# A change to a kernel

A Trainium2 kernel in raw Bass. Each change is traced through the code before it is run; then its result is given, and at the end why.

## The inputs

From the reference program:

~~~python
D_MODEL = 1024
BATCH = 1
SEQ = 256
DEPTH = 2
HEAD_DIM = 64
H_GDN = (3 * D_MODEL) // (8 * HEAD_DIM)
H_MOBA = D_MODEL // (4 * HEAD_DIM)
H_MLSTM = D_MODEL // HEAD_DIM - H_GDN - H_MOBA
W_GDN = H_GDN * HEAD_DIM
W_MOBA = H_MOBA * HEAD_DIM
W_MLSTM = H_MLSTM * HEAD_DIM
MIX_WIDTH = W_GDN + W_MOBA + W_MLSTM
CONV_WIDTH = 4
GDN_CHUNK = 64
MLSTM_CHUNK = 64
MOBA_BLOCK = 256
MOBA_TOPK = 3
MOBA_Q_BLOCK = 128
D_FF = 2816
N_SUB = 3
ALPHA = (2 * DEPTH) ** 0.25
BETA_INIT = (8 * DEPTH) ** -0.25
ADA_INIT = 0.1
LN_EPS = 1e-5
NORM_EPS = 1e-6
IN_SIZES = [3 * W_GDN, H_GDN, H_GDN, W_GDN,
            3 * W_MOBA,
            2 * W_MLSTM, W_MLSTM, H_MLSTM, H_MLSTM, W_MLSTM]
IN_SPLITS = [int(s) for s in np.cumsum(IN_SIZES)[:-1]]
D_IN = int(sum(IN_SIZES))
GRID_W = 64
CTX_LEN = 256
N_MIXERS = 4
Q_BLOCK = 128
ROPE_BASE = 10000.0
EPS = 1e-6
F32 = jnp.float32
MLA_HEADS = 16
MLA_Q_RANK = 384
MLA_KV_RANK = 256
MLA_NOPE = 64
MLA_ROPE = 32
MLA_V = 64
GLA_HEADS = 4
def setup_inputs(seed=0):
    out = dict(first_inputs(seed))
    for name, value in second_inputs(seed + 1).items():
        if name != "x":
            out[name + "_2"] = value
    return out
def setup_inputs(seed=0):
    import zlib
    import numpy as np
    out = dict(_drawn_inputs(seed))
    spreads = {}
    factors = {'ada_b': 3.015,
     'gdn_norm': 8.0,
     'mlstm_i_bias': 8.0,
     'mlstm_norm': 7.971,
     'ada_b_2': 2.808,
     'norm_g_2': 2.798,
     'mla_q_norm_2': 8.0,
     'mla_w_uq_2': 3.043,
     'mla_kv_norm_2': 8.0,
     'gla_b_gf_2': 7.374,
     'gla_b_gb_2': 8.0,
     'gla_o_norm_2': 5.885}
    for name, (base, spread) in spreads.items():
        noise = np.random.default_rng([zlib.crc32(name.encode()), seed]).standard_normal(out[name].shape)
        drawn = base * np.exp(spread * noise) if base else spread * noise
        out[name] = __import__('jax').numpy.asarray(drawn.astype(out[name].dtype))
    for name, factor in factors.items():
        out[name] = (out[name] * factor).astype(out[name].dtype)
    return out
~~~

## The kernel

This version passes the check below. Parts that the changes do not touch are left out, as marked.

~~~python
from contextlib import ExitStack
import numpy as np
import concourse.bass as bass
from concourse import mybir
ALU = mybir.AluOpType
ACT = mybir.ActivationFunctionType
AX = mybir.AxisListType
F32 = mybir.dt.float32
F32R = mybir.dt.float32r
P = 128
T = 256
D = 1024
# ... lines 13 to 24 left out
MLA_H, MLA_DK = 16, 96
# ... lines 26 to 43 left out
COLS = {}
_at = 0
for _name, _n in [("c", 8), ("c2", 16), ("ada_b", 144), ("ada_b2", 48), ("ln_g", 48), ("ln_b", 48),
# ... lines 47 to 54 left out
for _name, _n in [("ident", 128), ("ones", 256), ("blk", 128), ("pairs64", 6 * 64), ("halves", 448),
# ... lines 56 to 64 left out
        self.semaphore, self.found, self.count = semaphore, found, 0
# ... lines 66 to 70 left out
def build(nc, stream, cols_in, tab_in, wg_in, xt_in, ct_in, out, marks):
    found, order = {}, []
    with ExitStack() as ctx:
# ... lines 74 to 92 left out
        mod = sb("mod", [P, 2, 48])
# ... lines 94 to 104 left out
        PS = ctx.enter_context(nc.psum_tensor("ps", [P, 8, 512], F32))
        tensor_done, scalar_done = sem("tensor_done"), sem("scalar_done")
        vector_done, gpsimd_done = sem("vector_done"), sem("gpsimd_done")
# ... lines 108 to 113 left out
        def step(*key):
            return marks[key][1] if marks else 1
# ... lines 116 to 121 left out
        def bank(b, lo=0, hi=512):
            return PS[:, b, lo:hi]
# ... lines 124 to 127 left out
        def table(name, lo=0, n=None):
            a, m = TAB[name]
            return tab[:, a + lo:a + lo + (m - lo if n is None else n)]
        def col(name, i=0, n=1):
            a, _ = COLS[name]
            return cols[:, a + i:a + i + n]
        def tiles(ap, n):
            return ap.rearrange("p (t n) -> p t n", n=n)
        def over(ap, k):
            return ap.unsqueeze(1).to_broadcast([ap.shape[0], k, ap.shape[1]])
        def each(ap, n):
            return ap.unsqueeze(2).to_broadcast([ap.shape[0], ap.shape[1], n])
        wg = table("rope")[0:48, :]
        ident = table("ident")
        ones = table("ones", 0, 128)
        blk = table("blk")
# ... lines 144 to 196 left out
        k_rot, q_rot = table("neg_t"), table("neg_q")
# ... lines 198 to 210 left out
        a_qd = [a_b[d][0] for d in range(2)]
        a_kq = W(1024, 2048)
        a_e = [W(13312 + 2048 * i, 2048) for i in range(2)]
        a_kd, a_kdt = [W(18944 + 1024 * d, 1024) for d in range(2)], [W(20992 + 1024 * d, 1024) for d in range(2)]
        a_o, a_sq = W(13312, 2048), W(15360, 2048)
        a_y = tiles(W(7168, 2048), 256)
        a_rs = tab[:, TAB["neg_t"][0]:TAB["neg_t"][0] + 1024]
        a_end, a_tot = small[:, 40:44], small[:, 44:48]
        def tree_bank(li):
# ... lines 220 to 225 stand in the diff
            return GATE + p // 2 if m in SPLIT_MODS and p % 2 and p < 8 else None
        def is_late(m, ch):
            return m in SPLIT_MODS and ch >= GATE
        def by_rows(m, ch):
            return m == 0 and ch < GATE
# ... lines 231 to 237 stand in the diff
            if is_late(m, ch):
                return tiles(W(7168, 512), 256)
# ... lines 240 to 248 stand in the diff
            if in_slot(m, ch):
                return ring[:, found["chunk_no", "ada", m, ch][1] % RING, 0:256]
            return mod_acc(m, ch)[:, 2 * i]
        def mod_prod(m, ch):
            return ring[:, found["chunk_no", "ada", m, ch][1] % RING, :]
        block = ctx.enter_context(nc.Block())
        @block.tensor
        def _(eng):
            done = Steps(tensor_done, found)
            last = [None]
# ... lines 259 to 264 stand in the diff
                if parity:
                    last[0].then_inc(tensor_done, 1)
                    done.named()
                    eng.wait_ge(tensor_done, done.count)
            def take(*tag):
                held[0] = n = len(order)
                found[("chunk_no",) + tag] = ("", n)
                order.append(tag)
                eng.wait_ge(landed[n % RING], loads(n))
# ... lines 274 to 285 left out
            def leave(*tag):
                found[("chunk_no",) + tag] = ("", len(order))
                order.append(tag)
            def mod_cols(m, ch):
                eng.wait_ge(*step_of("modsum", m, ch))
                n = 1 if m < 6 else 2
                if ch == 0 and m:
                    eng.wait_ge(vector_done, step("mod", m - 1))
                late = 32 if is_late(m, ch) else 0
                for t in range(2):
                    for i in range(n):
                        c = (2 * ch + t) * n + i + late
                        mm(bank(7, c, c + 1), mod_sum(m, ch, i)[:, P * t:P * t + P], ones[:, 0:1], True, True)
                last[0].then_inc(tensor_done, 1)
                done.named("modcol", m, ch)
                if in_slot(m, ch):
                    found["chunk", found["chunk_no", "ada", m, ch][1]] = found["modcol", m, ch]
                if ch == 11:
                    found["modps", m] = found["modcol", m, ch]
            def ffn(l, f):
# ... lines 306 to 312 left out
                for p in range(12):
                    if p < FT // 2:
                        for j in (2 * p, 2 * p + 1):
# ... lines 316 to 341 left out
                            if j % 2 == 0 and late_ada(m, p):
                                leave("ada", m, late_ada(m, p))
                    if p >= 1:
# ... lines 345 to 359 left out
                                for i in range(2):
                                    if t == 0:
                                        eng.wait_ge(vector_done, step("h", m, 2 * p - 2 + i))
                                    down(i, t)
                                if t % 2 and t < KT - 1:
                                    last[0].then_inc(tensor_done, 1)
                                    done.named("accb", m, t // 2)
                        j = 2 * p - 1
# ... lines 368 to 378 stand in the diff
                    eng.wait_ge(scalar_done, step("sqc"))
                    for t in range(KT):
                        mm(bank(6, 0, 256), ones, sq_c[:, t], t == 0, t == KT - 1)
                    last[0].then_inc(tensor_done, 1)
                    done.named("ms2c")
                for t in range(KT):
                    eng.wait_ge(vector_done, step("res", m, t))
# ... lines 386 to 398 stand in the diff
                def head(ap, h, c=None):
                    a = ap[64 * (h % 2):64 * (h % 2) + 64, h // 2, :]
                    return a if c is None else a[:, P * c:P * c + P]
                def half(o, h):
                    return o[64 * (h % 2):64 * (h % 2) + 64, :]
                def project(o, w, ch, t, first=False):
                    for k in range(KT):
                        if first:
# ... lines 407 to 411 left out
                def weights(i, ch):
                    w = tiles(take("win", l, ch), 256)
                    if i in MIXER_ADA:
                        leave("ada", m + 1, MIXER_ADA[i])
                    return w
                held_w = [None, None]
                def part(name):
# ... lines 419 to 423 left out
                    if s in MOD_AT:
                        mod_cols(m + 1, MOD_AT[s])
                    elif s - 2 in MOD_AT and MOD_AT[s - 2] == GATE - 1:
                        eng.wait_ge(vector_done, step("mod", m + 1))
                    if kind == "p":
                        ch, t = [int(x) for x in what.split(".")]
                        if t == 0:
                            held_w[:] = [weights(6 + WIN_LATER.index(ch), ch), held[0]]
# ... lines 432 to 437 left out
                    elif kind == "q":
                        ch, o = int(what), beside(s, 256)
                        w = weights(6 + WIN_LATER.index(ch), ch)
# ... lines 441 to 464 left out
                    elif kind == "lm":
                        p = int(what)
                        for h in (2 * p, 2 * p + 1):
                            mm(half(beside(s, 256), h), each(ident[:, ROW_I + h:ROW_I + h + 1], 64)[:, 0, :], r_nm, True, True, free=True)
                    elif kind == "lb":
                        h = int(what)
                        mm(beside(s, 256), each(ident[:, ROW_I + h:ROW_I + h + 1], 128)[:, 0, :], r_max, True, True)
# ... lines 472 to 477 left out
                    else:
# ... lines 479 to 481 left out
                        for n in range(2):
                            for st in range(2):
                                for h in pair:
                                    o = half(bank(0, 256 * n, 256 * n + 256), h)
                                    lhs = ones[:, 0:64] if n else vt[:, st, 256 + 64 * h:256 + 64 * h + 64]
# ... lines 487 to 498 left out
                for i, ch in enumerate(WIN_FIRST):
# ... lines 500 to 504 left out
                    if i == 2:
                        mod_cols(m + 1, 0)
                    if i == 4:
# ... lines 508 to 514 left out
                        mod_cols(m + 1, 1)
# ... lines 516 to 522 left out
                for t in range(3):
                    mm(banks(4, 1536)[:, 256 * t:256 * t + 256],
                       table("pair", P * t, P)[ROW_B:ROW_B + 32, :], r_beta[ROW_B:ROW_B + 32, :], True, True)
                row_tile(1)
                for t in range(3):
                    mm(banks(4, 1536)[:, 768 + 256 * t:1024 + 256 * t],
                       table("pair", P * t, P)[0:32, :], r_cs[0:32, :], True, True)
# ... lines 530 to 533 left out
                for h in range(6):
                    mm(banks(1, 1536)[:, 256 * h:256 * h + 256], each(ident[0:32, h:h + 1], 128)[:, 0, :], r_cs[0:32, :], True, True)
# ... lines 536 to 617 left out
                def tt(h, c):
                    return g_tt[:, P * (2 * h + c):P * (2 * h + c) + P]
# ... lines 620 to 700 left out
            def mla():
# ... lines 702 to 708 left out
                            eng.wait_ge(scalar_done, step("xx6", k))
                        o = bank(n % 6) if cs == slice(0, 512) else bank(n % 6, cs.start, cs.stop)
                        mm(o, w[:, k, P * (n % 2):P * (n % 2) + P], xa[:, k, cs], k == 0, k == KT - 1)
                def ended(n):
                    if n % 2:
                        release()
                        found["in2", m, n] = found["chunk", held[0]]
                    else:
                        last[0].then_inc(tensor_done, 1)
# ... lines 718 to 724 stand in the diff
                        for k in range(2):
                            at = 256 * (g % 2) + P * i
                            mm(b, w[:, k, at:at + P], cq[:, 3 + k, :], k == 0, k == 1)
                    else:
                        for t in range(2):
                            for k in range(2):
                                at = P * (2 * i - 4 + t)
                                mm(b[:, 256 * t:256 * t + 256], cq[:, 3 + k, at:at + P], w[:, k, 512 + 256 * (g % 2):768 + 256 * (g % 2)], k == 0, k == 1)
                    if g % 2 and i == 3:
# ... lines 734 to 746 left out
                def queries(h):
# ... lines 748 to 751 left out
                    if h:
                        eng.wait_ge(vector_done, step("q_read", h - 1))
# ... lines 754 to 762 left out
                def scores(h):
                    eng.wait_ge(vector_done, step("q_read", h))
# ... lines 765 to 812 left out
                for i in range(2):
                    w = tiles(take("mla_in", i), 256)
                    early.append((w, held[0]))
                    ada(i)
                    for n in (2 * i, 2 * i + 1):
                        unit(n, w, CS)
                    if i == 0:
                        for t in range(KT):
                            eng.wait_ge(*step_of("sqx", t // 4))
# ... lines 822 to 834 stand in the diff
                    if i < 6:
                        ada(i)
                    if i == 5:
                        next_keys(0)
                    for n in (2 * i, 2 * i + 1):
                        if n >= 6:
                            eng.wait_ge(*step_of("in2_read", m, n - 6))
                        unit(n, w, slice(0, 512))
                        held[0] = mine
                        ended(n)
                        if n == 5:
                            for t in range(3):
                                eng.wait_ge(scalar_done, step("cqsq", t))
                                mm(bank(6), ones, tiles(cq_sq, 512)[:, t], t == 0, t == 2)
                            last[0].then_inc(tensor_done, 1)
                            done.named("cqsum", 0)
                        if n == 6:
                            eng.wait_ge(vector_done, step("cqe", 0))
                            for t in range(3, 5):
                                eng.wait_ge(scalar_done, step("cqsq", t))
                                mm(bank(6), ones, tiles(cq_sq, 512)[:, t], t == 3, t == 4)
                            last[0].then_inc(tensor_done, 1)
                            done.named("cqsum", 1)
                        if n >= 10:
                            if n == 10:
                                eng.wait_ge(vector_done, step("cqe", 1))
                                eng.wait_ge(vector_done, step("cqn", m))
                            else:
# ... lines 863 to 869 stand in the diff
                for n in range(8, 14):
                    eng.wait_ge(*step_of("in2_read", m, n))
                eng.wait_ge(vector_done, step("mod", 7))
                eng.wait_ge(scalar_done, step("k_rope"))
                def first_terms(lo, hi):
                    if lo == 0:
                        state["out_no"] = take_both("wout2", 0, 0)
                        eng.wait_ge(vector_done, step("olow", 0))
                        eng.wait_ge(vector_done, step("q_read", MLA_H - 1))
# ... lines 879 to 885 left out
                for h in range(MLA_H + 1):
                    if h < MLA_H:
# ... lines 888 to 892 left out
                    if h + 2 < MLA_H:
# ... lines 894 to 905 left out
                def next_sums(first):
                    for t in (first, first + 1):
                        eng.wait_ge(scalar_done, step("sq7", t))
                        mm(bank(6), ones, tiles(sq2, 512)[:, t], t == 0, t == KT - 1, free=True)
                for ch in range(4):
# ... lines 911 to 916 left out
                    for t in range(2):
# ... lines 918 to 922 left out
                            eng.wait_ge(vector_done, step("res2", m, n - 4))
                        at = slice(P * t, P * t + P)
                        for k in range(KT if n else 0):
                            mm(bank(b), hi[:, k, at], heads_hi(k), k == 0, False, free=True)
                            mm(bank(b), lo[:, k, at], heads_hi(k), False, False, free=True)
                            mm(bank(b), hi[:, k, at], whi_xa[:, k, :], False, k == KT - 1, free=True)
                        if t == 0:
                            last[0].then_inc(tensor_done, 1)
# ... lines 931 to 941 stand in the diff
                def where(u):
                    if u < 10:
                        return u % 6
                    if u < 18:
                        return (u - 10) % 4
                    return {18: 4, 19: 5, 20: 6, 21: 7, 22: 6, 23: 7, 24: 6}[u]
                def freed(u):
                    before = {18: 16, 19: 17, 20: 18, 21: 19, 22: 20, 23: 21, 24: 22}
                    return before.get(u, u - 6 if u < 10 else u - 4)
# ... lines 951 to 1109 left out
                for h in range(4):
                    for dvh in range(2):
                        mm(banks(4, 1024)[:, 256 * h:256 * h + 256], ones, tiles(a_sq, 256)[:, 2 * h + dvh], dvh == 0, dvh == 1)
# ... lines 1113 to 1120 left out
                def last_sums(ch):
                    eng.wait_ge(scalar_done, step("fsq", ch))
                    for t in (2 * ch, 2 * ch + 1):
                        mm(bank(0, 0, 256), ones, tiles(ff_sq, 256)[:, t], t == 0, t == KT - 1, free=True)
# ... lines 1125 to 1151 left out
            for ch in range(GATE):
                w = tiles(take("ada", 0, ch), 256)
# ... lines 1154 to 1160 left out
                if ch:
                    mod_cols(0, ch - 1)
            mod_cols(0, GATE - 1)
# ... lines 1164 to 1173 left out
        def _(eng):
# ... lines 1175 to 1179 left out
            for n, tag in enumerate(order):
# ... lines 1181 to 1186 left out
                if n == GATE - 2:
                    eng.dma_start(res[:, :, XS], xt_in.rearrange("(k p) t -> p k t", p=P)).then_inc(tokens_in, 16)
                if n == GATE + 5:
                    eng.dma_start(tab[:, HEAD:NTAB], tab_in[:, HEAD:NTAB]).then_inc(tables_in, 16)
                if n == wg_after:
                    eng.wait_ge(vector_done, step("q_read", MLA_H - 1))
# ... lines 1193 to 1202 left out
        def _(eng):
# ... lines 1204 to 1231 left out
            def modulate():
# ... lines 1233 to 1235 left out
                highs(m, res[:, :, XS], x[:, 0:8], mod[:, 0, 0:8], range(KT))
# ... lines 1237 to 1239 left out
            def context(half):
                x = tiles(aux[:, 0, 0:32], 2)
                md = tiles(mod[:, 0, :], 2)
# ... lines 1243 to 1246 left out
            def norm(m):
                to_ffn = m < 5 and m % 3
                if m == 5:
# ... lines 1250 to 1252 left out
                    eng.wait_ge(vector_done, step("ms2ce"))
# ... lines 1254 to 1261 left out
                eng.wait_ge(vector_done, step("ve", m))
# ... lines 1263 to 1296 left out
            def mixer(l):
# ... lines 1298 to 1367 left out
                act(rcoef[:, 0:1], col("row_log", l), ACT.Exp, "rco", m).then_inc(scalar_done, 1)
# ... lines 1369 to 1423 left out
            def mla():
# ... lines 1425 to 1431 left out
                md = tiles(mod[:, 0, :], 2)
# ... lines 1433 to 1490 left out
                for h in range(MLA_H + 1):
                    if h:
                        pt_copy(h - 1)
                    if h < MLA_H:
# ... lines 1495 to 1503 left out
            def gla():
# ... lines 1505 to 1511 left out
                md = tiles(mod[:, 1, :], 2)
# ... lines 1513 to 1516 left out
                def biased(d):
                    eng.wait_ge(tensor_done, step("ga", d))
                    for t in range(4):
                        act(a_u[d][:, 512 * t:512 * t + 512], bank(4 + t), ACT.Identity, *(("gu", d) if t == 3 else ()),
                            bias=col("b_g", 4 * d + t)).then_inc(scalar_done, 1)
# ... lines 1522 to 1639 left out
            act(c_cols[:, :, 0], col("c", 0, 8), ACT.Silu).then_inc(scalar_done, 1)
            act(sc[:, 0:8], col("c", 0, 8), ACT.Silu).then_inc(scalar_done, 1)
            eng.wait_ge(scalar_done, done.count)
            act(sc[:, 8:24], col("c2", 0, 16), ACT.Silu, "sc").then_inc(scalar_done, 1)
# ... lines 1644 to 1651 left out
        def _(eng):
# ... lines 1653 to 1657 left out
            def tt(o, a, b, op, *key):
                return do(v.tensor_tensor(o, a, b, op), *key)
            def ts(o, a, s1, op0, s2=None, op1=None, *key):
                return do(v.tensor_scalar(o, a, s1, None, op0) if op1 is None else v.tensor_scalar(o, a, s1, s2, op0, op1), *key)
# ... lines 1662 to 1664 left out
                return do(v.tensor_copy(o, a), *key)
            MUL, ADD, SUB = ALU.mult, ALU.add, ALU.subtract
            def mod_part(m, ch):
                vecs = [i for i in range(1 if m < 6 else 2) if i not in by_gpsimd(m, ch)]
                if not vecs:
                    return
                n = found["chunk_no", "ada", m, ch][1]
                w = tiles(ring[:, n % RING, :], 256)
                acc = mod_acc(m, ch)
# ... lines 1674 to 1680 stand in the diff
                        c = sc[:, k:k + 1] if m < 6 else sc[:, 8 + 2 * k + i:9 + 2 * k + i]
                        a = acc[:, 2 * i + k % 2, :]
                        if k < 2:
                            ts(a, w[:, k, :], c, MUL).then_inc(vector_done, 1)
                        else:
                            eng.wait_ge(vector_done, done.count + 1 - 2 * len(vecs))
                            stt(a, w[:, k, :], c, a, MUL, ADD, *(("modacc", m, ch) if k == KT - 1 and i == vecs[-1] else ())).then_inc(vector_done, 1)
                found["chunk", n] = found["modacc", m, ch]
                pair = acc.rearrange("p (v e) n -> p v e n", e=2)
                eng.wait_ge(vector_done, done.count)
# ... lines 1691 to 1703 stand in the diff
                if m >= 2:
                    eng.wait_ge(scalar_done, step("xm_a", m - 2))
                o = mod[:, m % 2, :]
                x = aux[:, m % 2, :]
                if m in SPLIT_MODS:
                    eng.wait_ge(vector_done, done.count)
                    tt(o[:, 0:16], bank(7, 0, 16), col("ada_b", 24 * m, 16), ADD, "mod", m).then_inc(vector_done, 1)
                    eng.wait_ge(vector_done, done.count)
                    ts(x[:, 0:8], o[:, 8:16], 1.0, ADD, None, None, "aux", m).then_inc(vector_done, 1)
                elif m < 6:
                    eng.wait_ge(vector_done, done.count)
                    tt(o[:, 0:24], bank(7, 0, 24), col("ada_b", 24 * m, 24), ADD, "mod", m).then_inc(vector_done, 1)
                    eng.wait_ge(vector_done, done.count)
                    ts(x[:, 0:8], o[:, 8:16], 1.0, ADD).then_inc(vector_done, 1)
                    if m % 3 == 1:
                        eng.wait_ge(vector_done, done.count)
                        ts(x[:, 8:16], o[:, 16:24], 1.0, ADD, None, None, "aux", m).then_inc(vector_done, 1)
                    else:
                        eng.wait_ge(vector_done, done.count)
# ... lines 1723 to 1729 stand in the diff
                    tt(tiles(x[:, 0:16], 2), tiles(x[:, 0:16], 2), each(col("norm_g", 8 * (m - 6), 8), 2), MUL, "aux", m).then_inc(vector_done, 1)
            def affine(o, i, scale, bias, kts, *key):
                eng.wait_ge(vector_done, done.count)
                for t in kts:
                    ts(o[:, t], i[:, t], scale[:, t:t + 1], MUL, bias[:, t:t + 1], ADD, *(key if t == kts[-1] else ())).then_inc(vector_done, 1)
                    if key:
                        found["xmt", key[1], t] = (vector_done.name, done.count)
            def lows(m, c):
                n = of_ffn(m // 3, (m % 3) // 2, c)
# ... lines 1739 to 1746 left out
            def modulate():
                m, x = 0, aux[:, 0, :]
                affine(xa[:, :, XS], res[:, :, XS], x[:, 0:8], mod[:, 0, 0:8], range(KT), "xm_d", m)
# ... lines 1750 to 1756 left out
            def norm(m):
                g = aux[:, m % 2, 8:16]
                eng.wait_ge(tensor_done, step("accb", m, 0))
                if m in SPLIT_MODS:
                    gate(m)
# ... lines 1762 to 1767 left out
                if m == 5:
                    eng.wait_ge(tensor_done, step("ms2c"))
                    ts(rs2[:, 0:256], bank(6, 0, 256), 1.0 / D, MUL, EPS, ADD, "ms2ce").then_inc(vector_done, 1)
# ... lines 1771 to 1780 left out
                if m < 5:
                    co = aux[:, (m + 1) % 2, :]
                    eng.wait_ge(vector_done, done.count)
                    tt(co[:, 16:24], col("ln_g", 8 * m, 8), co[:, 0:8], MUL).then_inc(vector_done, 1)
                    tt(co[:, 24:32], col("ln_b", 8 * m, 8), co[:, 0:8], MUL).then_inc(vector_done, 1)
                    eng.wait_ge(vector_done, done.count)
                    tt(co[:, 24:32], co[:, 24:32], mod[:, (m + 1) % 2, 0:8], ADD).then_inc(vector_done, 1)
# ... lines 1788 to 1790 left out
                ts(ff_rstd, bank(5, 0, 256), 1.0 / D, MUL, LN_EPS, ADD, "ve", m).then_inc(vector_done, 1)
# ... lines 1792 to 1806 left out
                else:
                    affine(res[:, :, XS], cen, col("ln_g", 40, 8), col("ln_b", 40, 8), range(4, 8))
# ... lines 1809 to 1811 left out
            def ffn(l, f):
# ... lines 1813 to 1815 left out
                for c, (kind, j) in enumerate(FFN_ORDER):
                    if kind == "w13":
                        eng.wait_ge(scalar_done, step("sil", m, j))
                        eng.wait_ge(vector_done, done.count)
                        tt(ff_h, ff_sil[j % 2], bank(4 + j % 3, 256, 512), MUL, "hf", m, j).then_inc(vector_done, 1)
                        if j >= 4:
                            eng.wait_ge(tensor_done, step("down", m, j - 4))
                        eng.wait_ge(vector_done, done.count)
                        copy(hhi[:, j % 4, :], ff_h).then_inc(vector_done, 1)
                        eng.wait_ge(vector_done, done.count)
                        tt(hlo[:, j % 4, :], ff_h, hhi[:, j % 4, :].bitcast(F32), SUB, "h", m, j).then_inc(vector_done, 1)
# ... lines 1827 to 1836 stand in the diff
                at = {"n": 0}
                def conv(t, src, *key):
                    y = qkv[:, t if t < 9 else t - 7]
                    def cw(tap):
                        return col("gconv", 36 * l + 9 * tap + t) if t < 9 else col("mconv", 24 * l + 6 * tap + t - 16)
                    eng.wait_ge(vector_done, done.count)
                    ts(y, src, cw(3), MUL).then_inc(vector_done, 1)
                    for back in (1, 2):
                        eng.wait_ge(vector_done, done.count)
                        stt(y[:, back:], src[:, :T - back], cw(3 - back), y[:, back:], MUL, ADD).then_inc(vector_done, 1)
# ... lines 1847 to 1857 left out
                def part(s):
# ... lines 1859 to 1867 left out
                    elif kind == "ms":
                        h = int(what)
                        eng.wait_ge(tensor_done, step("beside", m, s))
                        stt(m_s[:, h], beside(s), QS, table("neg_q", 0, 384), MUL, ADD, *key).then_inc(vector_done, 1)
# ... lines 1872 to 1874 left out
                    elif kind == "lb":
# ... lines 1876 to 1878 left out
                        tt(l_w[:, h, 0:256], table("neg_t", 0, 256), o, SUB).then_inc(vector_done, 1)
                        tt(l_w[:, h, 256:384], table("neg_t", 256 + P, P), o[:, P:T], SUB, *key).then_inc(vector_done, 1)
# ... lines 1881 to 1901 left out
                def fill(n):
                    for s in range(at["n"], at["n"] + n):
# ... lines 1904 to 1906 left out
                        if s - 1 in MOD_AT and MOD_AT[s - 1] == GATE - 1:
# ... lines 1908 to 1910 left out
                def rows():
# ... lines 1912 to 1917 left out
                    onesrow = table("ones")
# ... lines 1919 to 1921 left out
                    ts(rkeep, r_cs[:, P - 1:P], col("row_keep"), MUL).then_inc(vector_done, 1)
# ... lines 1923 to 1942 left out
                for i, ch in enumerate(WIN_FIRST):
# ... lines 1944 to 1946 left out
                    if ch == 12:
                        ts(r_u, bank(1, 256, 512), col("row_bias", l), ADD, col("row_sign"), MUL, "proj_read", m, i).then_inc(vector_done, 1)
# ... lines 1949 to 1971 left out
                tt(tiles(g_dt, 128), tiles(banks(1, 1536), 128), over(table("neg_t", 0, 128), 12), ADD, "gb_read", m).then_inc(vector_done, 1)
# ... lines 1973 to 1984 left out
                for g in range(2):
                    sl = slice(384 * g, 384 * g + 384)
                    eng.wait_ge(vector_done, done.count)
                    tt(tiles(g_tp[:, sl], 64), tiles(g_ap[:, sl], 64), over(table("halves", 0, 64), 6), MUL).then_inc(vector_done, 1)
                    eng.wait_ge(vector_done, done.count)
                    tt(tiles(g_tp[:, sl], 64), over(table("halves", 384, 64), 6), tiles(g_tp[:, sl], 64), SUB, "t0", m, g).then_inc(vector_done, 1)
# ... lines 1991 to 1994 left out
                for li in range(1, 6):
                    mask = table("halves", 64 * li, 64)
# ... lines 1997 to 2037 left out
                stt(xa[:, 0:3, CS], tiles(o_rstd, 256), col("gdn_norm", l), zg, MUL, MUL, "oa_done", m).then_inc(vector_done, 1)
# ... lines 2039 to 2045 left out
                for t in range(3):
                    stt(xa[:, 5 + t, CS], tiles(l_h, 256)[:, t], col("ml_norm", 3 * l + t), tiles(l_rstd, 256)[:, t], MUL, MUL,
                        *(("mixed", m) if t == 2 else ())).then_inc(vector_done, 1)
                norm(m)
            def mla():
                m = 6
                rope = table("rope")
                x3 = tiles(xn2, 512)
                eng.wait_ge(tensor_done, step("ms2", m))
                ts(rs2[:, 256:512], bank(6, 256, 512), 1.0 / D, MUL, EPS, ADD, "ms2e", m).then_inc(vector_done, 1)
# ... lines 2056 to 2081 stand in the diff
                    if h > 1:
                        eng.wait_ge(tensor_done, step("s2", h - 2))
                    q = q_h[h % 2]
                    eng.wait_ge(vector_done, done.count)
                    tt(q[0:96, :], PS[0:96, 0, :], rope[0:96, :], MUL).then_inc(vector_done, 1)
                    tt(q_rot[64:96, :], PS[96:128, 0, :], rope[96:128, :], MUL).then_inc(vector_done, 1)
                    eng.wait_ge(vector_done, done.count)
                    tt(q[64:96, :], q[64:96, :], q_rot[64:96, :], ADD, "q_read", h).then_inc(vector_done, 1)
                def maxima(h):
# ... lines 2091 to 2118 left out
                def out_low(ch):
                    n = found["chunk_no", "wout2", 0, ch][1]
                    eng.wait_ge(scalar_done, step("oround", ch))
                    tt(low[:, n % RING, :], ring[:, n % RING, :], low[:, (n + 1) % RING, :].bitcast(F32), SUB, "olow", ch).then_inc(vector_done, 1)
                q_part(0)
                q_part(1)
                for h in range(MLA_H + 1):
                    if h < MLA_H:
# ... lines 2127 to 2129 left out
                    if 12 <= h < 15:
                        out_low(h - 12)
                    if h < MLA_H:
                        normalise(h)
                    if h + 2 < MLA_H:
                        q_part(h + 2)
                    if h < 12:
                        kv_copy(h // 4 + 1, h % 4)
                    if h and h % 2 == 0:
                        out_part(h // 2 - 1)
# ... lines 2140 to 2147 stand in the diff
                            stt(res[:, t, cs], PS[:, (2 + t % 4) if t else 0, cs], mod[:, 0, 32 + 2 * t + s:33 + 2 * t + s], res[:, t, cs], MUL, ADD,
                                *(("res2", m, t) if s == 0 else ())).then_inc(vector_done, 1)
            def gla():
                m = 7
                eng.wait_ge(tensor_done, step("ms2", m))
                eng.wait_ge(vector_done, done.count)
                ts(rs2[:, 0:512], bank(6), 1.0 / D, MUL, EPS, ADD, "ms2e", m).then_inc(vector_done, 1)
                eng.wait_ge(scalar_done, step("rs2", m))
                eng.wait_ge(tensor_done, step("y2", 6, 7))
                eng.wait_ge(vector_done, done.count)
                x3 = tiles(xn2, 512)
                x = tiles(aux[:, 1, 0:32], 2)
                md = tiles(mod[:, 1, :], 2)
                for t in range(KT + 1):
                    if t < KT:
                        tt(x3[:, t], res[:, t, :], rs2[:, 0:512], MUL, "xn7", t).then_inc(vector_done, 1)
                    if t:
                        eng.wait_ge(vector_done, step("xn7", t - 1))
# ... lines 2166 to 2171 stand in the diff
                ones1 = table("ones")
                def sums(d, s):
                    for h in range(4):
                        do(v.tensor_tensor_scan(a_b[d][s][:, h], ones1, a_u[d][:, 512 * h + 256 * s:512 * h + 256 * s + 256], 0.0, MUL, ADD)).then_inc(vector_done, 1)
                def backward(s):
                    eng.wait_ge(vector_done, done.count)
                    tt(a_b[1][s], a_b[1][s], tiles(a_u[1], 512)[:, :, 256 * s:256 * s + 256], SUB, *(() if s else ("cum",))).then_inc(vector_done, 1)
                for d in range(2):
                    eng.wait_ge(scalar_done, step("gln", d))
# ... lines 2181 to 2205 left out
                def gather(li):
# ... lines 2207 to 2209 left out
                    if li < 0:
                        stt(tiles(a_c, 64), tiles(b, 64), 2.0, over(table("halves", 384, 64), 8), MUL, MUL, "lev_read", li).then_inc(vector_done, 1)
                    elif li < 6:
                        tt(tiles(a_cm, 64), tiles(b, 64), over(table("pairs64", 64 * li, 64), 8), MUL, "lev_read", li).then_inc(vector_done, 1)
# ... lines 2214 to 2261 left out
                for h in range(6):
                    if h < 4:
                        tt(o4[:, h], tiles(banks(0, 2048)[:, 512 * h:512 * h + 512], 256), over(tiles(a_rs, 256)[:, h], 2), MUL, "aon", h).then_inc(vector_done, 1)
                    if 0 < h < 5:
                        eng.wait_ge(vector_done, step("aon", h - 1))
                        for dvh in range(2):
                            k = 2 * h - 2 + dvh
                            eng.wait_ge(*(step_of("in2_read", m, 17 + k) if k else step_of("gate0")))
                            stt(a_y[:, k, :], o4[:, h - 1, dvh], col("o_norm", dvh), a_gate[:, k], MUL, MUL, "aod", k).then_inc(vector_done, 1)
# ... lines 2271 to 2275 left out
                for ch in range(4):
                    eng.wait_ge(tensor_done, step("y2", m, ch))
                    for t in (2 * ch, 2 * ch + 1):
                        stt(tiles(ff_res, 256)[:, t], bank(4 + ch, 256 * (t % 2), 256 * (t % 2) + 256), mod[:, 1, 32 + 2 * t:33 + 2 * t],
# ... lines 2280 to 2285 left out
                for t in range(KT):
                    stt(tiles(ff_cen, 256)[:, t], tiles(ff_res, 256)[:, t], col("final_g", t), ff_rstd, MUL, MUL,
# ... lines 2288 to 2290 left out
            for ch in range(GATE):
                eng.wait_ge(tensor_done, step("modrow", 0, ch))
                if ch >= 2:
                    eng.wait_ge(tensor_done, step("modcol", 0, ch - 2))
# ... lines 2295 to 2305 left out
        def _(eng):
            done = Steps(gpsimd_done, found)
            def mod_chunk(m, ch):
                n = found["chunk_no", "ada", m, ch][1]
# ... lines 2310 to 2315 left out
                nc.gpsimd.tensor_tensor(tiles(prod, 256), tiles(prod, 256), each(sc[:, 0:8], 256), ALU.mult).then_inc(gpsimd_done, 1)
# ... lines 2317 to 2321 left out
            for m in (2, 5):
                for ch in range(GATE):
                    mod_chunk(m, ch)
    return found, order
def constant_tables():
# ... lines 2327 to 2332 left out
    put("ones", np.ones((P, 256)))
# ... lines 2334 to 2336 left out
    both = [first[:, li] + first[:, li].T for li in range(6)]
# ... lines 2338 to 2356 left out
def parameter_columns(a):
    c = np.zeros((P, NCOLS), np.float32)
    def put(name, x, lo=0):
        at, _ = COLS[name]
# ... lines 2361 to 2367 left out
    put("ada_b2", by_tile(a["ada_b_2"]))
# ... lines 2369 to 2393 left out
def chunk_of(tag, a):
    kind = tag[0]
    if kind == "ada":
        m, ch = tag[1:]
# ... lines 2398 to 2406 left out
        l, ch = tag[1:]
# ... lines 2408 to 2445 left out
def kernel(**inputs):
# ... lines 2447 to 2455 left out
    _, (marks, order) = program(1, None)
    order = [tag for tag in order if tag != ("rounded",)]
    nc, _ = program(len(order), marks)
# ... lines 2459 to 2469 left out
~~~

## The check

Each version is built for the chip and then run in the instruction-level simulator with its race detector on. The run must end, and the outputs must be finite and agree with the reference within bounds. A version can fail by a data race, a semaphore race, a deadlock, NaN or inf, wrong values, a read of memory that it has not written, or a refusal by the build. The simulator fills memory that was never written with NaN and refuses most reads of bytes that still belong to an earlier tile. The race detector takes semaphore waits and drains, with what follows from them, as order. Queue order serves between TensorE's matmuls and transposes, except in the row-tile case below; on another engine it does not order a compute instruction's write after an earlier compute instruction's read, whatever the distance. It also counts as data races, when nothing orders them, two engines on one PSUM bank and 32-partition quadrant, reads included; two matmuls from different row tiles of one tiling mode into one bank and quadrant; and two Pool instructions in which different Q7 cores both read or both write the same 16 partitions, the cores being counted from each operand's start partition. A wait on an engine's compute instruction covers its earlier compute instructions. Most reads of SBUF or PSUM bytes last written under another tensor's name are refused, padding included.

## Change 1, to the kernel above

~~~diff
--- before.py
+++ after.py
@@ -220,6 +220,11 @@
             return 7 if li % 2 == 0 else 6
         GATE, SPLIT_MODS = 8, (0, 2, 5)
         MIXER_ADA = {0: 0, 1: 1, 3: 2, 4: 3, 6: 4, 8: 5, 10: 6, 11: 7}
+        LATE_MODS = [(6, ch) for ch in range(GATE, 12)] + [(7, ch) for ch in range(GATE)]
+        def ada_of(m, p):
+            if m != 5:
+                return p
+            return p - 2 if 2 <= p < GATE + 2 else None
         def beside(s, n=384):
             return bank(0, 0, n) if s % 2 == 0 else bank(7, 128, 128 + n)
         def late_ada(m, p):
@@ -231,7 +236,7 @@
         def by_gpsimd(m, ch):
             return [0] if m in (2, 5) and ch < GATE else []
         def mod_acc(m, ch):
-            if m == 7:
+            if m == 7 or m == 6 and ch >= GATE:
                 return tiles(W(12800 + 1024 * (ch % 4), 1024), 256)
             if m == 6:
                 return tiles(W(6144, 1024), 256)
@@ -240,9 +245,14 @@
             return tiles(W(6144 + 512 * (ch % 2), 512), 256)
         def mod_before(m, ch):
             if is_late(m, ch):
-                return ch - 1 if ch > GATE else None
-            back = {6: 1, 7: 4}.get(m, 2)
-            return ch - back if ch >= back else None
+                return (m, ch - 1) if ch > GATE else None
+            if (m, ch) in LATE_MODS:
+                i = LATE_MODS.index((m, ch))
+                return LATE_MODS[i - 4] if i >= 4 else None
+            if m == 7:
+                return None
+            back = {6: 1}.get(m, 2)
+            return (m, ch - back) if ch >= back else None
         def in_slot(m, ch):
             return m in (2, 5) and ch < GATE
         def mod_sum(m, ch, i):
@@ -259,6 +269,9 @@
             held = [None]
             def mm(o, l, r, start, stop, free=False):
                 last[0] = nc.tensor.matmul(o, l, r, start=start, stop=stop, skip_group_check=free)
+            def keep_clock(b, n):
+                for _ in range(n):
+                    nc.tensor.matmul(bank(b, 0, 256), ones, table("ones"), start=True, stop=True)
             def turn(o, i, k=128):
                 last[0] = nc.tensor.transpose(o, i, ident[0:k, 0:k])
             def row_tile(parity):
@@ -368,11 +381,12 @@
                         release()
                         c += 1
                         found["down", m, j] = found["down", m, j - 1] = found["chunk", held[0]]
-                    leave("ada", m + 1, p)
+                    if ada_of(m, p) is not None:
+                        leave("ada", m + 1, ada_of(m, p))
                     if p and late_ada(m, p - 1):
                         mod_cols(m, late_ada(m, p - 1))
-                    if p:
-                        mod_cols(m + 1, p - 1)
+                    if p and ada_of(m, p - 1) is not None:
+                        mod_cols(m + 1, ada_of(m, p - 1))
                 found["acc", m] = found["accb", m, 3] = found["down", m, FT - 1]
             def norm_sums(m):
                 if m == 5:
@@ -386,13 +400,18 @@
                     mm(bank(4, 0, 256), ones, tiles(ff_res, 256)[:, t], t == 0, t == KT - 1)
                 last[0].then_inc(tensor_done, 1)
                 done.named("mu", m)
-                if m % 3 != 1:
+                if m == 5:
+                    eng.wait_ge(vector_done, step("ms2ce"))
+                    keep_clock(6, 5)
+                if m % 3 != 1 and m != 5:
                     mod_cols(m + 1, 11)
                 for t in range(KT):
                     eng.wait_ge(scalar_done, step("sq", m, t // 2))
                     mm(bank(5, 0, 256), ones, tiles(ff_sq, 256)[:, t], t == 0, t == KT - 1)
                 last[0].then_inc(tensor_done, 1)
                 done.named("var", m)
+                if m < 5:
+                    keep_clock(6, 5)
             def mixer(l):
                 m = 3 * l + 1
                 at = {"n": 0, "slot": 0}
@@ -718,7 +737,7 @@
                         done.named("in2", m, n)
                 def ada(i):
                     for c in (2 * i, 2 * i + 1):
-                        leave("ada", 7, c)
+                        leave("ada", *LATE_MODS[c])
                 def keys_values(g, i):
                     w, b = state["ukv"], bank(6)
                     if i < 2:
@@ -822,13 +841,15 @@
                             mm(bank(6, 256, 512), ones, sq_x[:, t], t == 0, t == KT - 1)
                         last[0].then_inc(tensor_done, 1)
                         done.named("ms2", m)
+                        eng.wait_ge(vector_done, step("ve", 5))
+                        keep_clock(5, 4)
                 for i in range(2):
                     w, held[0] = early[i]
                     for n in (2 * i, 2 * i + 1):
                         unit(n, w, XS)
                         ended(n)
                 for c in (0, 1):
-                    mod_cols(7, c)
+                    mod_cols(*LATE_MODS[c])
                 for i in range(2, 7):
                     w = tiles(take("mla_in", i), 256)
                     mine = held[0]
@@ -863,7 +884,7 @@
                                 kv_read(0, n - 11)
                             keys_values(0, n - 10)
                     for c in (2 * i - 2, 2 * i - 1):
-                        mod_cols(7, c)
+                        mod_cols(*LATE_MODS[c])
                 eng.wait_ge(*step_of("in2_read", m, 12))
                 queries(0)
                 queries(1)
@@ -931,11 +952,16 @@
                             done.named("y2", m, n)
                     release()
                     found["y2", m, 2 * ch + 1] = found["chunk", held[0]]
+                    leave("ada", 7, GATE + ch)
                     if ch:
                         next_sums(2 * ch - 2)
+                        mod_cols(7, GATE + ch - 1)
+                mod_cols(7, 11)
                 next_sums(6)
                 last[0].then_inc(tensor_done, 1)
                 done.named("ms2", 7)
+                eng.wait_ge(vector_done, step("q_read", MLA_H - 1))
+                keep_clock(0, 7)
             def gla():
                 m = 7
                 at = {"u": 0}
@@ -1674,7 +1700,7 @@
                 if m == 0 and ch == 0:
                     eng.wait_ge(scalar_done, step("sc"))
                 if mod_before(m, ch) is not None:
-                    eng.wait_ge(tensor_done, step("modcol", m, mod_before(m, ch)))
+                    eng.wait_ge(tensor_done, step("modcol", *mod_before(m, ch)))
                 eng.wait_ge(landed[n % RING], loads(n))
                 for k in range(KT):
                     for i in vecs:
@@ -1691,13 +1717,17 @@
                 tt(pair[:, :, 0, :], pair[:, :, 0, :], pair[:, :, 1, :], ADD, "modsum", m, ch).then_inc(vector_done, 1)
             def gate(m):
                 eng.wait_ge(tensor_done, step("modps", m))
-                eng.wait_ge(tensor_done, step("modcol", m + 1, 10))
+                eng.wait_ge(tensor_done, step("modcol", m + 1, 10 if m < 5 else GATE - 1))
                 eng.wait_ge(vector_done, done.count)
                 tt(mod[:, m % 2, 16:24], bank(7, 48, 56), col("ada_b", 24 * m + 16, 8), ADD, "gate", m).then_inc(vector_done, 1)
                 eng.wait_ge(vector_done, done.count)
                 ts(aux[:, m % 2, 8:16], mod[:, m % 2, 16:24], 1.0, ADD, 0.5, MUL).then_inc(vector_done, 1)
+            def late_gate(m):
+                eng.wait_ge(tensor_done, step("modcol", 7, GATE - 1 if m == 6 else 11))
+                eng.wait_ge(vector_done, done.count)
+                tt(tiles(mod[:, m % 2, 32:48], 2), tiles(bank(7, 32, 48), 2), each(col("ada_b2", 24 * (m - 6) + 16, 8), 2), ADD, "gate", m).then_inc(vector_done, 1)
             def modulation(m):
-                if m in SPLIT_MODS:
+                if m in SPLIT_MODS or m >= 6:
                     eng.wait_ge(tensor_done, step("modcol", m, GATE - 1))
                 else:
                     eng.wait_ge(tensor_done, step("modps", m))
@@ -1723,7 +1753,7 @@
                         ts(x[:, 8:16], o[:, 16:24], 1.0, ADD, 0.5, MUL, "aux", m).then_inc(vector_done, 1)
                 else:
                     eng.wait_ge(vector_done, done.count)
-                    tt(tiles(o, 2), tiles(bank(7, 0, 48), 2), each(col("ada_b2", 24 * (m - 6), 24), 2), ADD, "mod", m).then_inc(vector_done, 1)
+                    tt(tiles(o[:, 0:32], 2), tiles(bank(7, 0, 32), 2), each(col("ada_b2", 24 * (m - 6), 16), 2), ADD, "mod", m).then_inc(vector_done, 1)
                     eng.wait_ge(vector_done, done.count)
                     ts(x[:, 0:16], o[:, 16:32], 1.0, ADD).then_inc(vector_done, 1)
                     eng.wait_ge(vector_done, done.count)
@@ -1827,10 +1857,12 @@
                     if c + 3 < len(FFN_ORDER):
                         lows(m, c + 3)
                     if kind == "w13" and j % 2:
-                        mod_part(m + 1, j // 2)
+                        if ada_of(m, j // 2) is not None:
+                            mod_part(m + 1, ada_of(m, j // 2))
                     elif kind == "w13" and late_ada(m, j // 2):
                         mod_part(m, late_ada(m, j // 2))
-                mod_part(m + 1, 11)
+                if ada_of(m, 11) is not None:
+                    mod_part(m + 1, 11)
                 norm(m)
             def mixer(l):
                 m = 3 * l + 1
@@ -2056,26 +2088,27 @@
                 eng.wait_ge(scalar_done, step("rs2", m))
                 for t in range(KT):
                     tt(x3[:, t, XS], res[:, t, XS], rs2[:, 256:512], MUL, "xn6", t).then_inc(vector_done, 1)
-                for ch in range(5):
-                    mod_part(7, ch)
+                for c in range(5):
+                    mod_part(*LATE_MODS[c])
                 eng.wait_ge(tensor_done, step("in2", m, 5))
                 eng.wait_ge(vector_done, done.count)
                 tt(k_rot[64:96, :], PS[64:96, 5, :], rope[64:96, :], MUL).then_inc(vector_done, 1)
                 tt(q_rot[64:96, :], PS[96:128, 5, :], rope[96:128, :], MUL, "in2_read", m, 5).then_inc(vector_done, 1)
                 eng.wait_ge(vector_done, done.count)
                 tt(k_rot[64:96, :], k_rot[64:96, :], q_rot[64:96, :], ADD, "kr").then_inc(vector_done, 1)
-                mod_part(7, 5)
-                for i, ch in ((0, 6), (1, 7)):
+                mod_part(*LATE_MODS[5])
+                for i, c in ((0, 6), (1, 7)):
                     eng.wait_ge(tensor_done, step("cqsum", i))
                     eng.wait_ge(scalar_done, step("xx6", 7))
                     ts(rs2[:, 512 * i:512 * i + 512], bank(6), 1.0 / (384, 256)[i], MUL, EPS, ADD, "cqe", i).then_inc(vector_done, 1)
-                    mod_part(7, ch)
+                    mod_part(*LATE_MODS[c])
                 eng.wait_ge(scalar_done, step("cqr", m))
                 for t in range(5):
                     g = col("q_norm", t) if t < 3 else col("kv_norm", t - 3)
                     stt(cq[:, t], cq[:, t], g, rs2[:, 0:512] if t < 3 else rs2[:, 512:1024], MUL, MUL, *(("cqn", m) if t == 4 else ())).then_inc(vector_done, 1)
-                for ch in range(8, 12):
-                    mod_part(7, ch)
+                for c in range(8, 12):
+                    mod_part(*LATE_MODS[c])
+                late_gate(6)
                 modulation(7)
                 def q_part(h):
                     eng.wait_ge(tensor_done, step("q2", h))
@@ -2140,8 +2173,10 @@
                     if h > 2 and h % 2:
                         heads_low((h - 3) // 2)
                 heads_low(7)
-                out_low(3)
                 for ch in range(4):
+                    mod_part(7, GATE + ch)
+                    if ch == 1:
+                        out_low(3)
                     for t in (2 * ch, 2 * ch + 1):
                         eng.wait_ge(tensor_done, step("y2", m, t))
                         for s, cs in ((1, CS), (0, XS)):
@@ -2166,6 +2201,7 @@
                         ts(xa[:, t - 1, XS], x3[:, t - 1, XS], x[:, t - 1, 0:1], MUL, md[:, t - 1, 0:1], ADD, "xd", t - 1).then_inc(vector_done, 1)
                 eng.wait_ge(tensor_done, step("in2", m, 0))
                 copy(a_r, bank(0), "in2_read", m, 0).then_inc(vector_done, 1)
+                late_gate(7)
                 for d in range(2):
                     eng.wait_ge(scalar_done, step("gu", d))
                     stt(a_ab[d], a_u[d], -1.0, a_u[d], MUL, ALU.max, "gab", d).then_inc(vector_done, 1)
~~~

### Trace

1. Hunks in diff order.
- `LATE_MODS` has 12 entries: (6,8)..(6,11), (7,0)..(7,7). `ada_of(5,p)` is p-2 for p=2..9.
- `mod_acc`: (6, ch≥8) moves to `W(12800 + 1024*(ch%4))`. `mod_before` now returns pairs.
- `keep_clock` adds matmuls into `bank(b,0,256)` with no increment.
- FFN tensor side: `leave` and `mod_cols` go through `ada_of`.
- `norm_sums`: m=5 waits `ms2ce` and fills bank 6; m<5 fills bank 6 after `var`.
- MLA tensor: chunks from `LATE_MODS`; `keep_clock(5,4)` after `ve` 5.
- Output loop: leaves (7,8+ch), runs `mod_cols(7,8..11)` into bank 7, then `keep_clock(0,7)`.
- Vector: `gate` waits modcol (6,7); new `late_gate`; `modulation` of 6 and 7 covers only 32 columns; `mod_part` moved; `late_gate(6)` before `modulation(7)`; `out_low(3)` later; `late_gate(7)` in `gla` after the `a_r` copy.

2. FFN of m=5. Do the leaves, sums and columns pair up? Tensor leaves (6,0) at p=2, (6,4) at p=6, (6,7) at p=9. `mod_cols(6,7)` runs at p=10. Vector takes odd j, j//2=2..9, so the same eight chunks. At p=10, 11 both sides get None, and the final `mod_part(m+1, 11)` is guarded. For the other m, `ada_of` is p, as before. They pair.

3. Bank 7 columns. With n=2, chunks 0..7 give c=0..31 and chunks 8..11 give 32..47. The late part of m=5 is 16..23 plus 32, so 48..55. They are disjoint. `gate(5)` waits modcol (6,7), which comes after the late columns at p≤8. The next bank 7 write is `mod_cols(6,8)` in MLA, behind `modsum` 6,8, a later vector step. That closes it.

4. Are (6,8..11) kept until `late_gate(6)`? `mod_cols(7,0..7)` write columns 0..31 with start=True. The Trainium skill's PSUM page says a starting matmul clears written-bits over the bank and not data, so 32..47 keep their values. `late_gate(6)` waits modcol (7,7), and tensor later waits `step("mod", 7)`, a vector step after both reads. The intervening `queries(0)` and `queries(1)` are read by vector from `PS[..., 0, :]`. No conflict shows.

5. Accumulator slots. `LATE_MODS` index i and i-4 share ch%4: (7,0) follows (6,8), (7,4) follows (7,0). (7,8..11) return None from `mod_before`, but vector has passed `late_gate(6)`'s wait on modcol (7,7), which covers (7,4..7). Whether W(12800..16895) holds attention data during the output loop rests on lines left out.

6. `mod` layout. Shift 0..15, scale 16..31, gate 32..47. `modulation` adds `ada_b2` columns +0..15 doubled; `late_gate` adds +16..23 doubled into 32..47. Sizes are 16 and 8 pairs. The `res2` reader uses `mod[:, 0, 32+2t+s]`, written by `late_gate(6)` many waited steps earlier. Legal and in order.

7. `keep_clock` places. m<5: bank 6 follows waits on `res` and `sq`, which come after the vector and scalar reads of the earlier phase. m=5: `ms2ce` is vector's read of bank 6; vector reaches it after `res` and needs only `ms2c`, already incremented, so no cycle. Bank 5 in MLA follows `ve` 5. Bank 0 before `gla`: its `y2` 0 contents are read at `res2` 6,0; the `sq7` waits in `next_sums` depend on the updated residual, which orders that read first. These close.

8. Output loop. For ch=0 tensor leaves (7,8); for ch=1 it leaves (7,9), then `mod_cols(7,8)`; the last is `mod_cols(7,11)` before `ms2` 7. Vector runs `mod_part(7, 8+ch)` before reading y2 of that ch. Banks for y2 are 0 and 2..5, sums use 6, columns use 7. Ring order around `take_both` is left out.

9. `late_gate(7)`. It waits modcol (7,11), then reads `bank(7, 32, 48)` on vector. What next writes bank 7 on tensor, and is it behind this read? Scalar's `biased(d)` does `eng.wait_ge(tensor_done, step("ga", d))` and reads `bank(4 + t)` for t=0..3: bank 7, all 512 columns, at t=3. So tensor's `ga` 0 group fills banks 4..7.

10. Vector order is: `copy(a_r, bank(0), "in2_read", m, 0)`; `late_gate(7)` (one tt, key `gate` 7); `eng.wait_ge(scalar_done, step("gu", 0))`; `stt` `gab` 0. `gu` 0 needs `ga` 0. So tensor cannot hold `ga` 0 for any vector step from `gab` 0 on, or it would never finish. The only vector increment in between is `gate` 7. Could tensor wait for that? The key ("gate", 7) is new with this change; earlier only `gate(m)` for 0, 2, 5 made such keys, and no tensor or scalar hunk adds a wait on it. The tensor lines of `gla` are unchanged.

11. The most recent vector step that tensor can have awaited before `ga` 0 is therefore the `a_r` copy, just in front of the bank 7 read. Once it completes, tensor may write bank 7 while vector still waits at `done.count` or is reading columns 32..47. Both touch all four quadrants. In the other direction vector waits for modcol (7,11) and `in2` 7,0, both before `ga` 0. Neither access is ordered after the other. The Trainium skill's PSUM page makes a TensorE write beside a VectorE read of one bank and quadrant a collision; on a late read the gate values would also be lost.

12. Weighing. The unordered pair in step 11 holds on every schedule, since no semaphore separates it. The W region in step 5 and ring order in step 8 remain unseen and are not needed. A wrong final gate value would be only a possible consequence of the same fault. The forecast is a data race on PSUM bank 7 between `late_gate(7)` and the `ga` 0 matmuls.

Verdict before the run: it fails with a data race (chance of passing: 8 in 100).

### Result

The version failed with a data race.

~~~text
PsumBankConflict: PSUM bank conflict (core 0): PE WRITE(ps) and the earlier DVE READ(ps) both use PSUM bank 7, partitions 0-31, and nothing orders them: the earlier instruction is DVE instruction #2134 and engine PE is only synchronized with DVE instructions through #2133.
Prior Instruction I-18380 : DVE TensorTensor wait:S[vector_done]>=2133 out=[dt.float32@mod_set+80:[[96, 128], [1, 16]]] in=[dt.float32@ps_set+3616:[[4096, 128], [1, 16]], dt.float32@cols_set+208:[[485, 128], [1, 8], [0, 2]]] op=AluOpType.add  update:S[vector_done]++1
Current Instruction I-10841 :  PE Matmult out=[dt.float32@ps_set+3584:[[4096, 128], [1, 512]]] in=[dt.float32@wk_set+17408:[[23552, 16], [1, 512]], dt.float32@tab_set+2752:[[3264, 16], [1, 128]]] start_tensor_calc=True stop_tensor_calc=True tile_size=(32, 128) tile_position=(0, 0)  update:S[tensor_done]++1
~~~

## Trying a fix

Steps 9 to 11 found it. PE's bank 7 write, `ps_set+3584`, is synchronized only through DVE #2133, the `a_r` copy; #2134 is `late_gate(7)`'s read at `ps_set+3616`. That read must precede the copy PE already awaits. The matching `late_gate(6)` is covered by `step("mod", 7)`.

~~~diff
--- before.py
+++ after.py
@@ -2200,7 +2200,7 @@
                         eng.wait_ge(vector_done, step("xn7", t - 1))
                         ts(xa[:, t - 1, XS], x3[:, t - 1, XS], x[:, t - 1, 0:1], MUL, md[:, t - 1, 0:1], ADD, "xd", t - 1).then_inc(vector_done, 1)
+                late_gate(7)
                 eng.wait_ge(tensor_done, step("in2", m, 0))
                 copy(a_r, bank(0), "in2_read", m, 0).then_inc(vector_done, 1)
-                late_gate(7)
                 for d in range(2):
                     eng.wait_ge(scalar_done, step("gu", d))
~~~

The gate read becomes #2133 and the `a_r` copy #2134. PE's wait on the copy, which `ga` needs as its operand, then covers the read. `late_gate(7)` needs only modcol (7,11), which tensor issues before `ms2` 7, so no cycle arises. The copy reads bank 0 and needs nothing from the gate. The remaining risk is a later fault in `gla` that the first run never reached; it weighs little, since the change adds nothing else there. Chance of passing: 88 in 100.

The patched version passed the check.

The run confirms that moving the read ahead of the copy cures the fault. It adds no wait and keeps every part of the change; the copy merely queues behind the gate add. The patched version was not run on a chip. That `ga` takes the copy as operand is a guess at left-out lines; that PE is synchronized through the copy is what the message shows. "needs only modcol (7,11)" is inexact: `late_gate` also waits for `done.count`, vector's own earlier work, so no cycle follows.

## Why change 1 failed

The rule is the check's: a wait on an engine's compute instruction covers its earlier compute instructions, never a later one, and two engines on one PSUM bank and quadrant need such an order. Before the change no gate read stood behind the `a_r` copy: `modulation(7)` read all 48 columns, and tensor's wait for `step("mod", 7)` covered it.

A chip could be harmed, depending on timing: the Trainium skill's PSUM page says a TensorE write and a VectorE read of one bank and quadrant at once raise a collision, and the reader mostly gets wrong data. A late read would also take the new projection for the gate.

The trace in hindsight. The forecast was right. Steps 9 to 11 decided it, and they hold. Step 10 inferred, from the dependency of `gu` 0 on `ga` 0 and from the key `gate` 7 having no hunk that waits for it, that the unprinted `gla` lines hold no covering wait; the message bears this out. Steps 5 and 8 left the W region and the ring order open. The patched version keeps both unchanged, so the check accepts them.

To carry over. When a PSUM read is added on VectorE, find the next TensorE write to that bank and the newest VectorE instruction it is ordered after, by its own waits or through another engine; a read placed behind that instruction is unprotected, even with no other work between.
